# A change to a kernel

A Trainium2 kernel in raw Bass. Each change is traced through the code before it is run; then its result is given, and at the end why.

## The inputs

From the reference program:

~~~python
D_MODEL = 1024
BATCH = 1
SEQ = 1024
DEPTH = 1
DEC_BATCH = 1
DEC_SEQ = 512
PAST_LEN = 128
D_S5 = D_MODEL // 2
S5_GROUP = 16
S5_GROUPS = D_S5 // S5_GROUP
S5_STATE = 64
N_DIR = 2
D_CONV = D_MODEL // 2
CONV_WIDTH = 3
N_MEM = 256
XATTN_HEADS = 4
XATTN_HEAD_DIM = D_MODEL // XATTN_HEADS
D_FF = -(-8 * D_MODEL // (3 * 256)) * 256
N_GATES = 2
D_IN = D_S5 + 3 * D_CONV + N_GATES * D_MODEL
EPS = 1e-6
DT_MIN = 1e-3
DT_MAX = 1e-1
kernel_name = "hybrid_s5_shortconv_memxattn_encoder"
~~~

The reference program's inputs, by name, type and shape:

~~~text
x_prompt: float32 [1, 1024, 1024]
x_sample: float32 [1, 512, 1024]
mem_prompt: float32 [1, 256, 1024]
mem_sample: float32 [1, 256, 1024]
norm_mix_g: float32 [1, 1024]
w_in: float32 [1, 1024, 4096]
b_gate: float32 [1, 2048]
s5_a_re: float32 [1, 2, 32, 64]
s5_a_im: float32 [1, 2, 32, 64]
s5_log_dt: float32 [1, 2, 32]
s5_b_re: float32 [1, 2, 32, 64, 16]
s5_b_im: float32 [1, 2, 32, 64, 16]
s5_c_re: float32 [1, 2, 32, 16, 64]
s5_c_im: float32 [1, 2, 32, 16, 64]
s5_d: float32 [1, 512]
w_glu_a: float32 [1, 512, 1024]
w_glu_b: float32 [1, 512, 1024]
conv_w: float32 [1, 3, 512]
w_conv_out: float32 [1, 512, 1024]
w_o: float32 [1, 1024, 1024]
norm_xattn_g: float32 [1, 1024]
norm_mem_g: float32 [1, 1024]
w_q: float32 [1, 1024, 1024]
w_kv: float32 [1, 1024, 2048]
w_xo: float32 [1, 1024, 1024]
norm_ffn_g: float32 [1, 1024]
w_gate_up: float32 [1, 1024, 5632]
w_down: float32 [1, 2816, 1024]
norm_final_g: float32 [1024]
~~~

## The kernel

This version passes the check below. Parts that the changes do not touch are left out, as marked.

~~~python
import math
import concourse.bass as bass
from concourse import mybir
F32 = mybir.dt.float32
F32R = mybir.dt.float32r
I32 = mybir.dt.int32
ALU = mybir.AluOpType
ACT = mybir.ActivationFunctionType
AX = mybir.AxisListType
P = 128
D = 1024
KT = D // P
T_PROMPT, T_SAMPLE = 1024, 512
T = T_PROMPT + T_SAMPLE
BLK = 512
NB = T // BLK
# ... lines 17 to 19 left out
DH = 512
HT = DH // P
# ... lines 22 to 25 left out
GROUPS, GP, NS = 32, 16, 64
GD = 2 * GROUPS
C = 8
NC = T // C
NCP, NCS = T_PROMPT // C, T_SAMPLE // C
PAIRS = (NC + 4) // 2
SLOT_S = NCP + 2
LAGS = 2 * C - 1
NPOW = C + 1
SLOTW = 1024
RING = 6
STAGES = [("kv", 16, 1), ("u", 4, 3), ("conv", 12, 3), ("co", 4, 6), ("gate", 16, 3), ("glu", 8, 6),
          ("wo", 8, 3), ("q", 8, 3), ("xo", 16, 2)]
SLOT0, RES0 = {}, {}
_n = _q = 0
for _name, _slots, _per in STAGES:
    SLOT0[_name], RES0[_name] = _n, _q
# ... lines 43 to 46 left out
GRP, HB = T // 2, T // 4
RINGF, RAWS = 6, 3
G_STEPS = FT
G_ENTRIES, G_RAWS = 7 * FT + 4 * CHUNKS, 6 * CHUNKS
PAIR0 = 14
SIDE = 2
# ... lines 53 to 58 stand in the diff
PRODUCTS = ((0, B11), (1, T2), (0, B21), (1, T3), (2, T1), (3, T4), (2, B22))
LOG2E = 1.4426950408889634
LN2_HI, LN2_LO = 0.693359375, -2.12194440e-4
QUAD = 4
WROW = 20 * GP
SCAN_STEPS = NCP
ROUND = 12582912.0
TWO_PI = (6.28125, 0.0019350051879882812, 3.0199159819185e-07)
class Count:
# ... lines 68 to 74 left out
    def enter(self, i, each):
        self.base, self.each, self.raised = self.n, each, 0
        self.n = self.base + i * each
# ... lines 78 to 80 left out
def build(nc, io, scratch):
# ... lines 82 to 94 left out
    ident = keep("ident", [P])
# ... lines 96 to 104 left out
    s5d = keep("s5d", [GROUPS])
# ... lines 106 to 111 left out
    def at(name, kb, shape, dt=F32):
        assert w0 + kb * K + 4 * math.prod(shape) <= nc.sbuf_usable_end, name
        return nc.alloc_sbuf_tensor_at(name, [P] + shape, dt, offset=w0 + int(kb * K))
# ... lines 115 to 124 left out
    NT0 = at("NT0", 86, [BLK])
    PA = at("PA", 88, [16, GD])
    BX, BY, CX, CY, BBX, BBY = (at(n, 36 + 2 * i, [GROUPS, GP]) for i, n in
# ... lines 128 to 131 left out
    TB = at("TB", 76, [2, 4 * NPOW * GP])
    TC = at("TC", 80.5, [2, 4 * NPOW * GP])
    TX = at("TX", 85, [4 * NPOW * GP])
    UB = at("UB", 48, [2, C, NC])
    CIN = at("CIN", 0, [HT, 2, T], F32R)
    XC = at("XC", 48, [T + 1])
    Z = at("Z", 54.25, [T + 3])
    TT = at("TT", 60.5, [2, BLK])
    COS = at("COS", 73, [2, T])
    H = at("H", 0, [PAIRS, GD, 2])
# ... lines 142 to 155 stand in the diff
    COL = [at(f"COL{n}", kb, [T]) for n, kb in enumerate((0, 24))]
    SB = at("SB", 85, [T])
    HR = at("HR", 0, [KT, T])
    SQ2 = at("SQ2", 48, [2, T])
    ACC2 = at("ACC2", 82, [T])
    NT = at("NT", 88, [BLK])
# ... lines 162 to 164 left out
    VL = at("VL", 56, [2, 2, 4, P])
    PB = at("PB", 64, [2, 4, NMEM])
    PT = at("PT", 72, [2, 2, BLK])
    QL = at("QL", 80, [2, 2, BLK])
    def low(name, kb, shape, dt=F32):
# ... lines 170 to 176 stand in the diff
    AF = low("AF", 84, [2, 2, GRP], F32R)
    RINGS = (96, 104, 112, 100, 108, 116)
    EH = [low(f"EH{n}", kb, [BLK], F32R) for n, kb in enumerate(RINGS)]
    EL = [low(f"EL{n}", kb + 2, [BLK], F32R) for n, kb in enumerate(RINGS)]
    SW = [at(f"SW{n}", 48 + 2 * n, [BLK]) for n in range(4)]
# ... lines 182 to 187 left out
    FSQ = low("FSQ", 0, [2, KT, HB])
    FACC = low("FACC", 24, [2, HB])
    ON = [low(f"ON{g}", 48 * g, [2, KT, GRP], F32R) for g in range(2)]
    SQX = at("SQX", 72, [2, GRP])
    XT1, XT4, XB22 = (at(n, 75 + 6 * i, [HT, HB]) for i, n in enumerate(("XT1", "XT4", "XB22")))
# ... lines 193 to 195 left out
    XD = nc.dram_tensor("scratch_XD", (7, 2, P, HT, HB), F32).ap()
    U_d, CO_d, G_d, V_d, W_d, BB_d, L_d, M_d, Y_d, KV_d, Q_d = (
# ... lines 198 to 201 left out
    PS = [nc.alloc_psum_tensor(f"bank{i}", [P, BLK], F32) for i in range(8)]
    sem = {}
    def S(name):
        if name not in sem:
            sem[name] = nc.alloc_semaphore(name)
        return sem[name]
# ... lines 208 to 210 left out
    whi, wlo = S("weights_hi"), S("weights_lo")
    res, evac = S("results"), S("evacuated")
    def loop(eng, times):
        return eng.Fori(0, times)
    block = nc.Block()
    block.__enter__()
    def zcols(b):
        return slice(b * BLK + (b == 2), (b + 1) * BLK + (b == 2))
    def blk(b):
        return slice(b * BLK, (b + 1) * BLK)
    def bank(q):
        return PS[(q - RES0["u"]) % RING]
    def key_bank(n):
        return PS[n % 4]
    def states_of(g, slot, n, odd):
        pairs = slice((slot + 1 + odd) // 2, (slot + 1 + odd) // 2 + n // 2)
# ... lines 227 to 232 stand in the diff
        return PS[6 + b if j == XO_SLOTS - 1 else 2 * (j % 3) + b][:, 0:HB]
    def sums_bank(b):
        return PS[6 + b % 2]
    def gcol(g, b):
        return slice(g * GRP + b * HB, g * GRP + (b + 1) * HB)
    def acol(b):
        return slice(b * HB, (b + 1) * HB)
# ... lines 240 to 243 left out
    def operand(kind, rg, ru):
        gate, up = raw_tile(rg), raw_tile(ru)
        return (gate[:, 0:BLK], SW[1][:], gate[:, BLK:], SW[2][:], SW[0][:], up[:, BLK:], SW[3][:])[kind]
    def down_operand(m, rd):
        return RAW[(rd + m // 2) % RAWS][:, m % 2 * BLK:(m % 2 + 1) * BLK]
    def one(a, i):
        return a[:, i] if isinstance(i, int) else a[:, bass.ds(i, 1)].rearrange(
            {3: "p o a -> p (o a)", 4: "p o a b -> p (o a) b"}[len(a.shape)])
    def tile_of(a, i):
        return a[i] if isinstance(i, int) else a[bass.ds(i, 1)].rearrange("o p t -> p (o t)")
    @block.sync
    def _(sp):
        def weights(n, parity, i=0):
            if not (isinstance(i, int) and n + 2 * i < 2):
                sp.wait_ge(wlo, n - 1 + 2 * i)
# ... lines 259 to 270 left out
        sp.dma_start(s5d[0:GP, :], io["s5_d"]).then_inc(S("consts_in"), 16)
# ... lines 272 to 298 left out
        for j in range(4):
            weights(SLOT0["u"] + j + 2, j % 2)
            sp.wait_ge(evac, RES0["u"] + NB * (j + 1))
            sp.dma_start(U_d[j * P:(j + 1) * P], UB[:, j % 2]).then_inc(S(f"u_stored{j % 2}"), 16)
        with loop(nc.sync, 6) as i:
            for par in range(2):
                weights(SLOT0["conv"] + par + 2, par, i)
        u_rows = U_d.rearrange("(g p) s c -> p s g c", p=GP)
        def load_v(it, par):
            g = bass.ds(2 * it, 2)
            sp.dma_start(VN[:, par], V_d[:, g, :, :].rearrange("p g d c -> p (g d) c")).then_inc(S(f"s5a_in{par}"), 16)
        def load_w(it, par):
            g = bass.ds(2 * it, 2)
            sp.dma_start(WK[:, par].rearrange("p (g d) c -> p g d c", d=2),
                         W_d[:, g, :].rearrange("p g (d c) -> p g d c", d=2)[:, :, :, 0:P]
                         ).then_inc(S(f"s5a_in{par}"), 16)
            sp.dma_start(BBL[:, par].rearrange("p (d g) c -> p d g c", d=2),
# ... lines 316 to 328 stand in the diff
                sp.wait_ge(S("bb_stored"), 32)
                for par in range(2):
                    load_v(par, par)
                    load_w(par, par)
# ... lines 333 to 365 stand in the diff
                sp.wait_ge(S("gate_made"), 2 * NB * i + NB * (par + 1))
# ... lines 367 to 388 stand in the diff
                sp.wait_ge(S("merged_lo"), NB * (j - 1))
            for dst, src in ((COL[b][:], CO_d[j]), (G2L[:, b], G_d[KT + j]), (G1L[:, b], G_d[j])):
                sp.dma_start(dst, src).then_inc(S(f"glu_in{b}"), 16)
        glu_loads(0)
        for j in range(KT):
            weights(SLOT0["glu"] + j + 2, j % 2)
# ... lines 395 to 405 left out
        with loop(nc.sync, 3) as i:
# ... lines 407 to 423 left out
        for par in range(2):
# ... lines 425 to 433 left out
        for par in range(2):
# ... lines 435 to 442 left out
        def xo_weights(j):
            sp.wait_ge(wlo, SLOT0["xo"] + j - 1)
            sp.dma_start(WR[:, j % 2, :], io["W_all"][SLOT0["xo"] + j % KT]).then_inc(raw[j % 2], 16)
        def raw_load(r, slot, used):
            if used is not None:
                sp.wait_ge(S("entry_lo"), used)
            sp.dma_start(raw_tile(r)[:], io["W_all"][slot]).then_inc(S(f"raw{r % RAWS}"), 16)
# ... lines 450 to 461 left out
        for g in range(2):
# ... lines 463 to 477 left out
            if g == 0:
                raw_load(r + G_RAWS, FFN_W, n + G_ENTRIES - 5)
                raw_load(r + G_RAWS + 1, FFN_W + 1, n + G_ENTRIES - 2)
                for m in range(4, 7):
                    sp.wait_ge(S(f"staged_out{m % 3}"), staged_count(HT - 1, m))
# ... lines 483 to 497 left out
    def _(pool):
        step = Count(S("pool_step"))
        def then(ins):
            step.up(ins)
            pool.wait_ge(step.sem, step.n)
        def tt(out, a, b, op):
            then(nc.gpsimd.tensor_tensor(out, a, b, op))
# ... lines 505 to 507 left out
        for par in range(2):
# ... lines 509 to 532 left out
        for d in range(2):
# ... lines 534 to 553 left out
            with loop(nc.gpsimd, 4) as i:
                step.enter(i, 8)
                for par in range(2):
# ... lines 557 to 569 left out
                    nc.gpsimd.tensor_tensor(v, v, cut(TX, C), ALU.add).then_inc(S("tables_made"), 1)
                    pool.wait_ge(S("tables_made"), made + 1)
# ... lines 572 to 578 left out
                    nc.gpsimd.tensor_tensor(w, w, cut(TX, NPOW), ALU.add).then_inc(S("tables_made"), 1)
                    pool.wait_ge(S("tables_made"), made + 2)
# ... lines 581 to 596 left out
    def _(pe):
        def product(out, w, x, first, last, onto=False):
# ... lines 599 to 604 left out
        def xin(k, b):
            return XN[:, 0, k, blk(b)], XN[:, 1, k, blk(b)]
        def dense(q, i, each, par, tiles, ins):
            for r, (cols, b) in enumerate((t, b) for t in tiles for b in range(NB)):
                pe.wait_ge(evac, q + r - RING + 1 + each * i)
                for k, c in enumerate(cols):
                    last = product(bank(q + r)[:], wts(par, c), ins(k, b), k == 0, k == len(cols) - 1)
                last.then_inc(res, 1)
        def last_pair(name, norm):
            q = RES0[name] + NB * (KT - 2)
            pe.wait_ge(wlo, SLOT0[name] + KT - 1)
            dense(q, 0, 0, 0, K8, xin)
            q += NB
            pe.wait_ge(wlo, SLOT0[name] + KT)
# ... lines 619 to 627 left out
        def slots(name, times, tiles, ins, first=0):
            per = NB * len(tiles)
            with nc.tensor.Fori(first, times) as i:
                for par in range(2):
                    pe.wait_ge(wlo, SLOT0[name] + par + 1 + 2 * i)
                    dense(RES0[name] + per * par, i, 2 * per, par, tiles, ins)
        K8 = [list(range(KT))]
        K4 = [list(range(HT)), list(range(HT, 2 * HT))]
        def first_pair(name, ready, norm=None):
            q = RES0[name]
            pe.wait_ge(wlo, SLOT0[name] + 1)
            pe.wait_ge(evac, q - 4 if name == "u" else q + NB - RING)
            for k in range(KT):
                pe.wait_ge(*ready(k))
                for b in range(NB):
                    last = product(bank(q + b)[:], wts(0, k), xin(k, b), k == 0, k == KT - 1)
# ... lines 644 to 647 left out
            pe.wait_ge(wlo, SLOT0[name] + 2)
            q += NB
            for b in range(NB):
                pe.wait_ge(evac, q + b - RING + 1)
                for k in range(KT):
                    last = product(bank(q + b)[:], wts(1, k), xin(k, b), k == 0, k == KT - 1)
                last.then_inc(res, 1)
                if norm is not None and b == 0:
                    sums(norm, ACC2, range(2, NB))
        def first_half_pair(name, ready, ins):
            q = RES0[name]
# ... lines 659 to 666 stand in the diff
            pe.wait_ge(wlo, SLOT0[name] + 2)
            dense(q + 2 * NB, 0, 0, 1, K4, ins)
        def sums(norm, acc, blocks=range(NB)):
            if norm:
                pe.wait_ge(S("squares_added"), KT * norm)
            else:
                pe.wait_ge(S("x_acc"), KT)
            for b in blocks:
                if b == 2 and norm < 3:
                    pe.wait_ge(S("rms"), NB * norm + 1)
                nc.tensor.matmul(sums_bank(b)[:], ones[:], acc[:, blk(b)], start=True, stop=True
                                 ).then_inc(S("sums"), 1)
        def key(n):
            pe.wait_ge(wlo, n + 1)
# ... lines 681 to 687 left out
        def value(half, j):
            par = j % 2
            pe.wait_ge(wlo, KT + 4 * half + j + 1)
# ... lines 691 to 716 left out
        for b in range(NB):
            nc.tensor.matmul(PS[b][:], ones[:], ACC[:, blk(b)], start=True, stop=True).then_inc(S("sums"), 1)
        for j in range(1, 4):
            value(1, j)
        pe.wait_ge(S("rms"), NB)
        first_pair("u", lambda k: (S("x_lo"), k + 1))
# ... lines 723 to 732 stand in the diff
                pe.wait_ge(S(f"s5a_in{par}"), 48 * (i + 1))
                for j in range(4):
                    last = nc.tensor.transpose(PS[par][:, j * P:(j + 1) * P], VN[:, par, j, :], ident[:])
                last.then_inc(S("v_turned"), 1)
                if not isinstance(i, int):
                    pe.wait_ge(S("lags_staged"), it - 1)
                for g in range(2):
                    out = PS[6 + par][0:GP, g * LAGS * GP:(g + 1) * LAGS * GP]
                    bf, bb = BBL[:, par, g], BBL[:, par, 2 + g]
                    kf, kb = WK[:, par, 2 * g], WK[:, par, 2 * g + 1]
                    z = (C - 1) * GP
                    nc.tensor.matmul(out[:, z:z + GP], bb, kb[:, z:], start=True, stop=False)
                    nc.tensor.matmul(out[:, z:z + GP], bf, kf[:, 0:GP], start=False, stop=True)
                    nc.tensor.matmul(out[:, 0:z], bb, kb[:, 0:z], start=True, stop=True)
                    last = nc.tensor.matmul(out[:, z + GP:], bf, kf[:, GP:], start=True, stop=True)
                last.then_inc(S("lags"), 1)
                pe.wait_ge(S("v_staged"), it + 1)
# ... lines 750 to 755 stand in the diff
                                            u, start=True, stop=True)
                last.then_inc(S("states_fwd"), 1)
                for g in range(2):
                    u = one(U, 2 * it + g)
                    out = PS[4 + par][:, g * NC:(g + 1) * NC]
                    w = VT[:, par, (2 * g + 1) * P:(2 * g + 2) * P]
                    last = nc.tensor.matmul(out, w, u, start=True, stop=True)
                last.then_inc(S("states_bwd"), 1)
        s5a(0)
# ... lines 765 to 782 stand in the diff
                        o = out[:, c0:c0 + n]
                        h = H[:, slot // 2:(slot + n) // 2, d * GROUPS + QUAD * q + g, :]
                        last = nc.tensor.matmul((o[:, ::-1] if d else o).rearrange("p (s t) -> p s t", t=2),
                                                WO[q][:, g, d, :], h, start=False, stop=d == 0 and c0 > 0)
                if g % 2:
# ... lines 788 to 794 stand in the diff
        last_pair("wo", 1)
        first_pair("q", lambda k: (S("hn_lo"), k + 1), 1)
        slots("q", 4, K8, xin, first=1)
        pe.wait_ge(evac, RES0["xo"] - NB)
        def scores(n):
# ... lines 800 to 802 left out
            par, mem = n % 2, slice(b * BLK // T_PROMPT * NMEM, (b * BLK // T_PROMPT + 1) * NMEM)
# ... lines 804 to 847 left out
        for n in range(HEADS * NB):
# ... lines 849 to 851 left out
            else:
                if n == HEADS * NB - 2:
                    pe.wait_ge(wlo, SLOT0["xo"] + 1)
# ... lines 855 to 862 left out
        for j in range(1, XO_SLOTS):
# ... lines 864 to 869 left out
            pe.wait_ge(wlo, SLOT0["xo"] + j + 1)
# ... lines 871 to 879 left out
        def ffn_step(n, p, s, g, first=False, side=False):
# ... lines 881 to 968 left out
    def _(act):
        def copy(out, in_, scale=1.0):
            return nc.scalar.activation(out, in_, ACT.Copy, scale=scale)
        def hi(m, q, i=0, each=0, di=1):
# ... lines 973 to 975 left out
            copy(WHI[:, par, :], WR[:, par, :]).then_inc(whi, 1)
# ... lines 977 to 980 left out
        def roots(norm):
            for b in range(NB):
                act.wait_ge(S("sums"), NB * norm + b + 1)
                root(RB[:, blk(b)], sums_bank(b)[:]).then_inc(S("root"), 1)
# ... lines 985 to 988 left out
        def x_tile(k):
            act.wait_ge(S(f"x_in{k % 4}"), 16 * (k // 4 + 1))
            copy(XN[:, 0, k, :], XS[k % 4][:], gains[:, 0, k:k + 1]).then_inc(S("x_hi"), 1)
# ... lines 992 to 996 left out
        copy(WHI[:, 0, :], WR[:, 0, :]).then_inc(whi, 1)
        act.wait_ge(S("gains_in"), 16)
        for k in range(KT):
            if k % 2 == 0:
                act.wait_ge(S(f"mem_in{k // 2}"), 16)
            copy(MN[:, 0, k, :], MEM[:, k, :], gains[:, 1, k:k + 1]).then_inc(S("mem_hi"), 1)
        act.wait_ge(raw[1], 16)
        copy(WHI[:, 1, :], WR[:, 1, :]).then_inc(whi, 1)
# ... lines 1005 to 1015 left out
        for n in range(3, 2 * KT):
# ... lines 1017 to 1023 left out
            if n == KT + 5:
                for b in range(NB):
                    act.wait_ge(S("sums"), b + 1)
                    root(RB[:, blk(b)], PS[b][:]).then_inc(S("root"), 1)
# ... lines 1028 to 1031 left out
        with loop(nc.scalar, 2) as i:
            for par in range(2):
                act.wait_ge(S(f"kv_stored{par}"), 128 * i)
            for jj in range(2):
                j = 2 * i + jj
                for part in range(3):
# ... lines 1038 to 1044 left out
                    if part == 2:
                        if jj == 1:
                            act.wait_ge(S("tables_made"), 32 * i)
                        for b in range(NB):
                            n = NB * jj + b
                            act.wait_ge(S("cin"), n + 1 + 2 * NB * i)
                            apart()
                            copy(one(CIN, j)[:, 0, blk(b)], TT[:, n % 2, :]).then_inc(S("cin_hi"), 1)
# ... lines 1053 to 1055 left out
        def states_away(it, src, d, signal):
            src = src[:, 0:2 * NC].rearrange("p (g c) -> p g c", g=2)
            for slot, n, c in ((0, NCP, 0), (SLOT_S, NCS, NCP)):
                for odd in range(2):
                    dst = states_of(d * GROUPS + 2 * it, slot, n, odd)
                    copy(dst, src[:, :, c + odd:c + n:2]).then_inc(signal, 1)
        def s5a(i):
            for par in range(2):
                it = 2 * i + par
                act.wait_ge(S("v_turned"), it + 1)
                if not isinstance(i, int):
                    act.wait_ge(S("states_bwd"), it - 1)
                copy(VT[:, par, :], PS[par][:]).then_inc(S("v_staged"), 1)
                act.wait_ge(S("states_fwd"), it + 1)
                apart()
                states_away(it, PS[2 + par], 0, S("h_fwd"))
# ... lines 1072 to 1075 left out
        def gate(i):
            for par in range(2):
                hi_pair("gate", i, NB, par)
                act.wait_ge(S("gate_stored"), 32 * i + 16 * par)
                copy(bcol[:, par:par + 1], bgate[:, bass.ds(2 * i + par, 1)]).then_inc(S("bias"), 1)
                act.wait_ge(S("bias"), 2 * i + par + 1)
                for b in range(NB):
                    n = NB * par + b
                    act.wait_ge(evac, RES0["gate"] + n + 1 + 2 * NB * i)
                    nc.scalar.activation(GS[:, blk(b)], TG[:, n % 2, :], ACT.Sigmoid, bias=bcol[:, par:par + 1]
                                         ).then_inc(S("gate_made"), 1)
        for par in range(2):
            act.wait_ge(S(f"lags_stored{par}"), 128)
        with loop(nc.scalar, 8) as i:
            gate(i)
        def y_split(k):
            act.wait_ge(S(f"y_in{k}"), 128)
            if k == 1:
                act.wait_ge(S("gate_stored"), 16 * 2 * KT)
            copy(y_part(0, k).rearrange("p (c t) -> p c t", t=C), YL[:, k].rearrange("p t c -> p c t")
# ... lines 1096 to 1109 stand in the diff
                hi_pair("glu", i, 6, par)
                for b in range(NB):
                    act.wait_ge(evac, RES0["glu"] + 6 * par + b + 1 + 12 * i)
                    nc.scalar.activation(SB[:, blk(b)], SB[:, blk(b)], ACT.Sigmoid).then_inc(S("glu_gate"), 1)
                if isinstance(i, int) and par:
                    act.wait_ge(res, RES0["glu"] + 6 * KT)
                for b in range(NB):
                    act.wait_ge(S("merged"), NB * par + b + 1 + 2 * NB * i)
                    apart()
                    copy(one(XN[:, 0], j)[:, blk(b)], SB[:, blk(b)]).then_inc(S("merged_hi"), 1)
        with loop(nc.scalar, 3) as i:
            glu(i)
        glu(3)
# ... lines 1123 to 1144 left out
        def split_residual(name, norm):
            gain = gains[:, norm + 1, :]
            for k in range(KT):
# ... lines 1148 to 1152 left out
                copy(XN[:, 0, k, :], HR[:, k, :], gain[:, k:k + 1]).then_inc(S("hn_hi"), 1)
# ... lines 1154 to 1175 left out
        for n in range(HEADS * NB):
# ... lines 1177 to 1184 left out
            copy(PT[:, n % 2, 1, :], PS[5][:]).then_inc(S("pt_staged"), 1)
# ... lines 1186 to 1192 left out
        def entry_hi(n, p, src):
            copy(EH[p][:], src).then_inc(S("entry_hi"), 1)
# ... lines 1195 to 1205 left out
        def act_hi(s, kk, b):
            act.wait_ge(S("acts"), 2 * s + b + 1)
            copy(AF[:, 0, kk, acol(b)], (UP1, UP2)[b][:]).then_inc(S("act_hi"), 1)
        def ffn_step(n, p, s, odd, rg, ru, follow, rd, ng, nu, i, fresh=False, side=None, roots=None, close=False):
            for j in range(7):
# ... lines 1211 to 1215 left out
                if j == 0:
                    if not (isinstance(s, int) and s == 0):
                        act.wait_ge(S("summed"), 5 * s - 3)
                    copy(S1T[:], PS[0][:, 0:HB]).then_inc(S("first_kept"), 1)
# ... lines 1220 to 1253 left out
        def staged_hi(a, m, f, made):
# ... lines 1255 to 1259 left out
            copy(SH[m % 3][:], SF[f][:]).then_inc(S("staged_hi"), 1)
# ... lines 1261 to 1273 left out
        def x_hi(j):
            act.wait_ge(S("x_made"), (1, 6, 7, 5, 3, 8, 4)[j])
            copy(XH[j][:], (XF[0], XF[1], XF[2], XF[3], XT1, XT4, XB22)[j][:]).then_inc(S("x_high"), 1)
        def side_square(g, k):
            if g and k == 0:
                for m in range(4, 7):
                    act.wait_ge(S(f"staged_out{m % 3}"), staged_count(HT - 1, m))
# ... lines 1281 to 1291 left out
        for j in range(XO_SLOTS):
# ... lines 1293 to 1305 left out
            if j == 14:
                x_hi(2)
                x_hi(3)
                act.wait_ge(wlo, SLOT0["xo"] + XO_SLOTS - 1)
                next_hi(0, 0, 0, 0, 0, 1, 0)
            if j == 15:
# ... lines 1312 to 1314 left out
                act.wait_ge(wlo, SLOT0["xo"] + XO_SLOTS)
# ... lines 1316 to 1355 left out
    def _(dve):
        step = Count(S("vector_step"))
        def then(ins):
            step.up(ins)
            dve.wait_ge(step.sem, step.n)
        V = nc.vector
        def tt(out, a, b, op):
            then(V.tensor_tensor(out, a, b, op))
# ... lines 1364 to 1366 left out
        def lo(m, di_i=0):
            par = m % 2
            dve.wait_ge(whi, m + 1 + di_i)
            V.tensor_tensor(WLO[:, par, :], WR[:, par, :], WHI[:, par, :].bitcast(F32), ALU.subtract
                            ).then_inc(wlo, 1)
# ... lines 1372 to 1379 left out
        def reciprocals(norm):
            for b in range(NB):
                dve.wait_ge(S("root"), NB * norm + b + 1)
                newton(RB[:, blk(b)], sums_bank(b)[:], NT if norm else NT0).then_inc(S("rms"), 1)
# ... lines 1384 to 1441 left out
        def mem_sum(k):
            dve.wait_ge(S("mem_sq"), k + 1)
            if k:
                dve.wait_ge(S("mem_acc"), k)
                V.tensor_tensor(MACC[:], MACC[:], MSQ[:, k % 2, :], ALU.add).then_inc(S("mem_acc"), 1)
# ... lines 1447 to 1453 left out
        def values_out(half):
            for m in range(M2 // P):
                n = KT + 4 * half + m
                dve.wait_ge(res, KT + 4 * (half + 1))
                if half:
                    dve.wait_ge(S(f"kv_stored{n % 2}"), 16 * (KT // 2 + 2))
                V.tensor_scalar(VVS[:, m, :], PS[4 * half + m][:], rcol[:, m:m + 1], None, ALU.mult).then_inc(evac, 1)
        def x_tile(k):
# ... lines 1462 to 1466 left out
            if k:
                dve.wait_ge(S("x_acc"), k)
                V.tensor_tensor(ACC[:], ACC[:], SQ[:, k % 2, :], ALU.add).then_inc(S("x_acc"), 1)
# ... lines 1470 to 1493 left out
        for n in range(3, 2 * KT):
# ... lines 1495 to 1512 left out
            if n == KT + 6:
                for b in range(NB):
                    dve.wait_ge(S("root"), b + 1)
                    newton(RB[:, blk(b)], PS[b][:], NT0).then_inc(S("rms"), 1)
# ... lines 1517 to 1521 left out
        for par in range(2):
            dve.wait_ge(S(f"kv_stored{par}"), 128)
        for j in range(4):
            lo(SLOT0["u"] + j + 1)
            if j >= 2:
                dve.wait_ge(S(f"u_stored{j % 2}"), 16)
            for b in range(NB):
                src = take(RES0["u"] + NB * j + b)
                V.tensor_tensor(UB[:, j % 2, :, b * 64:(b + 1) * 64].rearrange("p s c -> p c s"),
                                src.rearrange("p (c s) -> p c s", s=C),
                                RB[:, blk(b)].rearrange("p (c s) -> p c s", s=C), ALU.mult).then_inc(evac, 1)
        for par in range(2):
            dve.wait_ge(S(f"u_stored{par}"), 32)
        for col in (0, T_PROMPT + 1, T + 2):
            step.up(V.memset(Z[:, col:col + 1], 0.0))
        dve.wait_ge(step.sem, step.n)
        with loop(V, 2) as i:
            step.enter(i, 2)
            for jj in range(2):
# ... lines 1541 to 1558 left out
                for w, z in ((0, 0), (2, 2)):
                    then(V.scalar_tensor_tensor(out=XC[:], in0=Z[:, z:z + T + 1], scalar=tap[:, w:w + 1],
                                                in1=XC[:], op0=ALU.mult, op1=ALU.add)) if w == 0 else \
                        V.scalar_tensor_tensor(out=XC[:], in0=Z[:, z:z + T + 1], scalar=tap[:, w:w + 1],
                                               in1=XC[:], op0=ALU.mult, op1=ALU.add).then_inc(S("conv"), 1)
                dve.wait_ge(S("conv"), jj + 1 + 2 * i)
                def cin_lo(b):
                    n = NB * jj + b
                    dve.wait_ge(S("cin_hi"), n + 1 + 2 * NB * i)
                    rest(one(CIN, j)[:, 1, blk(b)], TT[:, n % 2, :], one(CIN, j)[:, 0, blk(b)]
                         ).then_inc(S("cin_lo"), 1)
                for b in range(NB):
                    n = NB * jj + b
                    src = take(q + 6 + b, i, each)
                    if b == 2:
                        dve.wait_ge(S("cin_lo"), n - 1 + 2 * NB * i)
                    V.tensor_tensor(TT[:, n % 2, :], src, RB[:, blk(b)], ALU.mult
                                    ).then_inc(evac, 1)
                    dve.wait_ge(evac, q + 7 + b + each * i)
                    V.tensor_tensor(TT[:, n % 2, :], TT[:, n % 2, :], XC[:, zcols(b)], ALU.mult
                                    ).then_inc(S("cin"), 1)
                    if b:
                        cin_lo(b - 1)
                cin_lo(NB - 1)
            step.leave(2)
        def conv_out(i):
            for par in range(2):
                lo(SLOT0["co"] + par + 1, 2 * i)
                for e in range(2):
                    dve.wait_ge(S(f"co_stored{e}"), 32 * i + 16 * par)
                    for b in range(NB):
                        V.tensor_copy(COS[:, e, blk(b)], take(RES0["co"] + 6 * par + 3 * e + b, i, 12)
                                      ).then_inc(evac, 1)
        dve.wait_ge(S("tables_made"), 32)
        for par in range(2):
# ... lines 1594 to 1605 stand in the diff
                dve.wait_ge(S("lags"), it + 1)
# ... lines 1607 to 1614 stand in the diff
                    for odd in range(2):
# ... lines 1616 to 1622 stand in the diff
        dve.wait_ge(S("h_bwd"), 64)
        scan = Count(S("scan"))
        def advance(pair, step, both):
            def seqs(s, p0=0, p1=P):
                a = H[p0:p1, bass.ds(pair + s // 2, SLOT_S // 2 + 1 if both else 1), :, s % 2]
                return a[:, ::SLOT_S // 2, :] if both else a
            n = 2 if both else 1
            def wide(a, p0=0, p1=P):
                return a[p0:p1].unsqueeze(1).to_broadcast([p1 - p0, n, GD])
            half = P // 2
            nxt = seqs(step + 1)
            scan.up(V.tensor_tensor(S1[:, 0:n, :], seqs(step), wide(LR), ALU.mult))
            real = scan.n
            scan.up(V.tensor_tensor(S2[0:half, 0:n, :], seqs(step, half, P), wide(LI, half, P), ALU.mult))
            scan.up(V.tensor_tensor(S2[half:P, 0:n, :], seqs(step, 0, half), wide(LI, 0, half), ALU.mult))
            dve.wait_ge(scan.sem, real)
            scan.up(V.tensor_tensor(nxt, nxt, S1[:, 0:n, :], ALU.add))
            dve.wait_ge(scan.sem, scan.n)
            scan.up(V.tensor_tensor(nxt, nxt, S2[:, 0:n, :], ALU.add))
            dve.wait_ge(scan.sem, scan.n)
        def gates(i, both, pair, steps):
            for par in range(2):
                lo(SLOT0["gate"] + par + 1, 2 * i)
                for b in range(NB):
                    n = NB * par + b
                    src = take(RES0["gate"] + n, i, 2 * NB)
                    if both != "first" or n >= 2:
                        dve.wait_ge(S("gate_made"), n - 1 + 2 * NB * i)
                    V.tensor_tensor(TG[:, n % 2, :], src, RB[:, blk(b)], ALU.mult).then_inc(evac, 1)
                for s in range(steps[par]):
                    advance(pair, steps[0] * par + s, both is not False)
        gates(0, "first", 0, (8, 8))
        with V.Fori(1, 4) as i:
            scan.enter(i - 1, 80)
            gates(i, True, 8 * i, (8, 8))
            scan.leave(3)
        with V.Fori(4, 7) as i:
            scan.enter(i - 4, 90)
            gates(i, False, 9 * i - 4, (9, 9))
# ... lines 1662 to 1673 stand in the diff
                q = RES0["glu"] + 6 * par
                lo(SLOT0["glu"] + par + 1, 2 * i)
                dve.wait_ge(S("merged_lo"), NB * par + 2 * NB * i)
                for b in range(NB):
                    V.tensor_copy(SB[:, blk(b)], take(q + b, i, 12)).then_inc(evac, 1)
                def merged_lo(b):
                    n = NB * par + b
                    dve.wait_ge(S("merged_hi"), n + 1 + 2 * NB * i)
                    rest(one(XN[:, 1], j)[:, blk(b)], SB[:, blk(b)], one(XN[:, 0], j)[:, blk(b)]
                         ).then_inc(S("merged_lo"), 1)
                for b in range(NB):
# ... lines 1685 to 1687 left out
                    V.tensor_tensor(SB[:, blk(b)], src, SB[:, blk(b)], ALU.mult).then_inc(evac, 1)
                    dve.wait_ge(evac, q + NB + b + 1 + 12 * i)
                    dve.wait_ge(S(f"glu_in{par}"), 48 * (i + 1))
                    tt(SB[:, blk(b)], SB[:, blk(b)], G1L[:, par, blk(b)], ALU.mult)
                    dve.wait_ge(S("gated_conv"), j + 1)
                    V.tensor_tensor(SB[:, blk(b)], SB[:, blk(b)], G2L[:, par, blk(b)], ALU.add
# ... lines 1694 to 1702 left out
        def add_squares(norm, k, sq):
            dve.wait_ge(S("squares"), KT * (norm - 1) + k + 1)
            dve.wait_ge(S("squares_added"), KT * (norm - 1) + k)
            V.tensor_tensor(ACC2[:], ACC2[:], sq, ALU.add).then_inc(S("squares_added"), 1)
        def residual(name, norm, first):
            def pair(i):
                for par in range(2):
# ... lines 1710 to 1713 left out
                    for b in range(NB):
                        src = take(RES0[name] + NB * par + b, i, 2 * NB)
                        h = one(HR, j)[:, blk(b)]
                        V.tensor_tensor(h, src, XR[:, par, blk(b)] if first else h, ALU.add).then_inc(evac, 1)
# ... lines 1718 to 1723 left out
            def last(j):
                for b in range(NB):
# ... lines 1726 to 1729 left out
                    V.tensor_tensor(h, src, XR[:, j % 2, blk(b)] if first else h, ALU.add).then_inc(evac, 1)
# ... lines 1731 to 1762 left out
        def maxima(n):
            par = n % 2
            for half in range(2):
                dve.wait_ge(S("scores"), 2 * n + half + 1)
# ... lines 1767 to 1799 left out
        def entry_lo(n, p, src):
            dve.wait_ge(S("entry_hi"), n + 1)
            V.tensor_tensor(EL[p][:], src, EH[p][:].bitcast(F32), ALU.subtract).then_inc(S("entry_lo"), 1)
        def combine_two(s, rg, ru, i):
            gate, up = raw_tile(rg), raw_tile(ru)
            dve.wait_ge(S(f"raw{ru % RAWS}"), raw_count(ru, i))
            V.tensor_tensor(SW[0][:], up[:, 0:BLK], up[:, BLK:], ALU.add).then_inc(S("combined"), 1)
            dve.wait_ge(S(f"raw{rg % RAWS}"), raw_count(rg, i))
            dve.wait_ge(S("combined"), 4 * s + 1)
            V.tensor_tensor(SW[1][:], SW[0][:], gate[:, 0:BLK], ALU.subtract).then_inc(S("combined"), 1)
        def combine_rest(s, rg, ru):
            gate, up = raw_tile(rg), raw_tile(ru)
            V.tensor_tensor(SW[2][:], gate[:, 0:BLK], up[:, 0:BLK], ALU.subtract).then_inc(S("combined"), 1)
            dve.wait_ge(S("combined"), 4 * s + 2)
            V.tensor_tensor(SW[3][:], gate[:, BLK:], SW[1][:], ALU.subtract).then_inc(S("combined"), 1)
        def next_lo(kind, n, p, s, rg, ru, i):
            entry_lo(n, p, operand(kind, rg, ru))
        def with_first(out, bk, kept, made, j, s):
            dve.wait_ge(S("products"), 7 * s + j + 1)
            dve.wait_ge(*made)
            V.tensor_tensor(out[:], PS[bk][:, 0:HB], kept[:], ALU.add).then_inc(S("summed"), 1)
        def gated(s, b):
            dve.wait_ge(S("silu"), 2 * s + b + 1)
            dve.wait_ge(S("summed"), 5 * s + (4, 3)[b])
            up, gate = (UP1, UP2)[b], (SG1, SG2)[b]
            V.tensor_tensor(up[:], up[:], gate[:], ALU.mult).then_inc(S("acts"), 1)
# ... lines 1826 to 1885 left out
        def down_add(d, g, m):
            for r in range(4):
                dve.wait_ge(S("down_made"), 16 * d + 4 * m + r + 1)
                h = HR[:, 2 * m + r // 2, gcol(g, r % 2)]
                V.tensor_tensor(h, PS[4 + r][:, 0:HB], h, ALU.add).then_inc(S("down_added"), 1)
        def last_add(d, b, k):
            dve.wait_ge(S("down_made"), 16 * d + 8 * b + k + 1)
            h = HR[:, k, gcol(d // CHUNKS, b)]
            V.tensor_tensor(h, PS[2 + (8 * b + k + 2) % RING][:, 0:HB], h, ALU.add).then_inc(S("down_added"), 1)
# ... lines 1895 to 1918 left out
        def side_add(g, k):
            dve.wait_ge(S("side_squares"), KT * g + k + 1)
            if k:
                dve.wait_ge(S("side_added"), KT * g + k)
                V.tensor_tensor(FA[:], FA[:], FS[:], ALU.add).then_inc(S("side_added"), 1)
# ... lines 1924 to 1980 left out
        for j in range(XO_SLOTS):
            if 0 < j < XO_SLOTS - 1:
                lo(SLOT0["xo"] + j + 1)
            if 1 <= j <= KT:
                dve.wait_ge(S("squares"), KT + j)
                dve.wait_ge(S("squares_added"), KT + j - 1)
                V.tensor_tensor(FA[:], FA[:], SQX[:, (j - 1) % 2, :], ALU.add).then_inc(S("squares_added"), 1)
# ... lines 1988 to 2020 left out
            for b in range(2):
                dve.wait_ge(res, RES0["xo"] + 2 * j + b + 1)
                h = HR[:, j % KT, gcol(j // KT, b)]
                V.tensor_tensor(h, xo_bank(j, b), h, ALU.add).then_inc(evac, 1)
# ... lines 2025 to 2056 left out
        def final_add(b, k):
            dve.wait_ge(S("final_squares"), KT * b + k + 1)
            if k:
                dve.wait_ge(S("final_added"), 7 * b + k)
                V.tensor_tensor(FACC[:, b, :], FACC[:, b, :], FSQ[:, b, k, :], ALU.add).then_inc(S("final_added"), 1)
# ... lines 2062 to 2081 left out
def kernel(**inputs):
# ... lines 2083 to 2094 left out
    co = tiles(a["w_conv_out"][0]).reshape(4, 2, P, 512).transpose(0, 2, 1, 3).reshape(4, P, SLOTW)
    glu = np.concatenate([tiles(a["w_glu_b"][0]), tiles(a["w_glu_a"][0])], 2)
# ... lines 2097 to 2113 left out
    half = np.where(np.arange(P) < P // 2, -1.0, 1.0)
# ... lines 2115 to 2144 left out
~~~

## The check

Each version is built for the chip and then run in the instruction-level simulator with its race detector on. The run must end, and the outputs must be finite and agree with the reference within bounds. A version can fail by a data race, a semaphore race, a deadlock, NaN or inf, wrong values, a read of memory that it has not written, or a refusal by the build. The simulator fills memory that was never written with NaN and refuses most reads of bytes that still belong to an earlier tile.

## Change 1, to the kernel above

~~~diff
--- before.py
+++ after.py
@@ -53,6 +53,7 @@
 STAGE0 = SIDE
 FFN_W = SLOT0["xo"] + KT
 XO_SLOTS = 2 * KT
+Y_SPLITS = (GROUPS // 4, 3 * GROUPS // 8, GROUPS // 2 - 1)
 B11, T2, B21, T3, T1, T4, B22 = range(7)
 STAGED = (T1, B11, T3, B22, T2, B21, T4)
 OPIECES = (((0, 0, BLK, 0),), ((0, BLK, GRP, 0), (1, 0, 2 * BLK - GRP, GRP - BLK)), ((1, 2 * BLK - GRP, GRP, 0),))
@@ -142,14 +143,13 @@
     U = at("U", 49, [GROUPS, NC])
     VT = at("VT", 73, [2, 4 * P])
     LL = at("LL", 79, [2, 2, LAGS * GP])
-    DM = at("DM", 83, [GROUPS, GP])
     VN = at("VN", 85, [2, 4, P])
     WK = at("WK", 89, [2, 4, P])
     BBL = at("BBL", 93, [2, 4, GP])
     S1, S2 = at("S1", 91, [2, GD]), at("S2", 92, [2, GD])
     TG = at("TG", 73, [2, BLK])
     GS = at("GS", 77, [T])
-    WO, ML = [at("WO0", 83, [QUAD, 2, P])], [at("ML0", 87, [QUAD, P])]
+    WO, ML = [at("WO0", 83, [QUAD, 2, P])], [at(f"ML{q}", 87 + 2 * q, [QUAD, P]) for q in range(2)]
     YHL = at("YHL", 0, [2, HT, T], F32R)
     YH1 = at("YH1", 73, [2, T], F32R)
     G1L, G2L = at("G1L", 48, [2, T]), at("G2L", 60, [2, T])
@@ -170,7 +170,7 @@
         return nc.alloc_sbuf_tensor_at(name, [P] + shape, dt, offset=base + int(kb * K))
     YL = low("YL", 0, [HT, C, NC])
     WO += [low(f"WO{q}", 42 + 6 * q, [QUAD, 2, P]) for q in range(1, GROUPS // QUAD)]
-    ML += [low(f"ML{q}", 46 + 6 * q, [QUAD, P]) for q in range(1, GROUPS // QUAD)]
+    ML += [low(f"ML{q}", 46 + 6 * q, [QUAD, P]) for q in range(2, GROUPS // QUAD)]
     XH = [low(f"XH{n}", 12 * n, [HT, HB], F32R) for n in range(7)]
     XL = [low(f"XL{n}", 12 * n + 6, [HT, HB], F32R) for n in range(7)]
     XF = [low(f"XF{n}", 12 * n + 6, [HT, HB]) for n in range(7)]
@@ -227,6 +227,10 @@
         return H[:, pairs, bass.ds(g, 2), 1 - odd].rearrange("p s g -> p g s")
     def y_part(low, k):
         return YHL[:, low, k] if k > 1 else YH1[:, low] if k else XN[:, low, KT - 1]
+    def y_block(a, b):
+        return a[:, blk(b)].rearrange("p (c t) -> p c t", t=C)
+    def yl_block(b):
+        return YL[:, HT - 1, :, b * BLK // C:(b + 1) * BLK // C].rearrange("p t c -> p c t")
     def s5b_in(q):
         return S(f"s5b_in{q // 2 + 1 if q > 1 else q}")
     def xo_bank(j, b):
@@ -316,13 +320,6 @@
                          BB_d[:, :, g, :].rearrange("d p g c -> p d g c")).then_inc(S(f"s5a_in{par}"), 16)
         for j in range(4):
             weights(SLOT0["co"] + j + 2, j % 2)
-            if j == 0:
-                sp.wait_ge(S("cin_lo"), NB * HT)
-                sp.wait_ge(S("tables_made"), 32)
-                for par in range(2):
-                    sp.wait_ge(S(f"u_stored{par}"), 32)
-                for s in range(C):
-                    sp.dma_start(U[GP * s:GP * (s + 1)], u_rows[:, s]).then_inc(S("u_in"), 16)
             if j == 2:
                 for par in range(2):
                     sp.wait_ge(S(f"tables_stored{par}"), 2 * 4 * 32)
@@ -333,33 +330,48 @@
             for e in range(2):
                 sp.wait_ge(evac, RES0["co"] + 6 * j + 3 * (e + 1))
                 sp.dma_start(CO_d[2 * j + e], COS[:, e, :]).then_inc(S(f"co_stored{e}"), 16)
-        def s5a(i, last=False):
+            if j == 0:
+                sp.wait_ge(S("cin_lo"), NB * HT)
+                sp.wait_ge(S("tables_made"), 32)
+                for par in range(2):
+                    sp.wait_ge(S(f"u_stored{par}"), 32)
+            if j < 2:
+                for s in range(4 * j, 4 * j + 4):
+                    sp.dma_start(U[GP * s:GP * (s + 1)], u_rows[:, s]).then_inc(S("u_in"), 16)
+        def s5a_loads(it, par):
+            sp.wait_ge(S("v_turned"), it + 1)
+            load_v(it + 2, par)
+            sp.wait_ge(S("lags"), it + 1)
+            load_w(it + 2, par)
+        def store_lags(it, par):
+            sp.wait_ge(S("lags_staged"), it + 1)
+            sp.dma_start(L_d[:, bass.ds(2 * it, 2), :], LL[0:GP, par].rearrange("p a b -> p a b")
+                         ).then_inc(S(f"lags_stored{par}"), 16)
+        for par in range(2):
+            s5a_loads(par, par)
+        for par in range(2):
+            store_lags(par, par)
+        with nc.sync.Fori(1, 7) as i:
             for par in range(2):
-                it = 2 * i + par
-                if not last:
-                    sp.wait_ge(S("v_turned"), it + 1)
-                    load_v(it + 2, par)
-                    sp.wait_ge(S("lags"), it + 1)
-                    load_w(it + 2, par)
-                sp.wait_ge(S("lags_staged"), it + 1)
-                sp.dma_start(L_d[:, bass.ds(2 * it, 2), :], LL[0:GP, par].rearrange("p a b -> p a b")
-                             ).then_inc(S(f"lags_stored{par}"), 16)
-        with loop(nc.sync, 7) as i:
-            s5a(i)
-        s5a(7, last=True)
+                s5a_loads(2 * i + par, par)
+                store_lags(2 * i + par, par)
+        for par in range(2):
+            store_lags(14 + par, par)
         for par in range(2):
             sp.wait_ge(S(f"lags_stored{par}"), 8 * 16)
         for s in range(C):
             sp.dma_start(M_d[GP * s:GP * (s + 1)],
                          L_d[:, :, (C - 1 - s) * GP:(C - 1 - s) * GP + P]).then_inc(S("m_stored"), 16)
-        def s5b_loads(q):
-            g = slice(QUAD * q, QUAD * (q + 1))
-            sp.dma_start(WO[q][:].rearrange("p g d c -> p g (d c)"), W_d[:, g, GP:GP + 2 * P]
-                         ).then_inc(s5b_in(q), 16)
-            sp.dma_start(ML[q][:], M_d[:, g, :]).then_inc(s5b_in(q), 16)
+        def load_wo(q):
+            sp.dma_start(WO[q][:].rearrange("p g d c -> p g (d c)"),
+                         W_d[:, QUAD * q:QUAD * (q + 1), GP:GP + 2 * P]).then_inc(s5b_in(q), 16)
+        def load_ml(q):
+            sp.dma_start(ML[q][:], M_d[:, QUAD * q:QUAD * (q + 1), :]).then_inc(s5b_in(q), 16)
         sp.wait_ge(S("m_stored"), 128)
         sp.wait_ge(S("states_bwd"), 16)
-        s5b_loads(0)
+        load_wo(0)
+        for q in range(2):
+            load_ml(q)
         with loop(nc.sync, 8) as i:
             for par in range(2):
                 weights(SLOT0["gate"] + par + 2, par, i)
@@ -367,22 +379,18 @@
                 sp.dma_start(tile_of(G_d, 2 * i + par), GS[:]).then_inc(S("gate_stored"), 16)
         sp.wait_ge(res, RES0["glu"])
         for q in range(1, GROUPS // QUAD):
-            s5b_loads(q)
+            load_wo(q)
+            if q > 1:
+                load_ml(q)
         sp.wait_ge(S("gate_stored"), 16 * 2 * KT)
         y_rows = Y_d.rearrange("(t p) g c -> g p t c", p=GP)
         def load_y(q):
             k, half = q // 2, q % 2
-            sp.wait_ge(S(f"y_stored{k}"), 16 * (half + 1))
+            sp.wait_ge(S(f"y_stored{q % 4}"), 16 * (q // 4 + 1))
             for g in range(4 * half, 4 * half + 4):
                 sp.dma_start(YL[GP * g:GP * (g + 1), k], y_rows[8 * k + g]).then_inc(S(f"y_in{k}"), 16)
-        quads = GROUPS // QUAD
-        for q in range(quads):
-            if q:
-                load_y(q - 1)
-            sp.wait_ge(S("y_made"), 2 * (q + 1))
-            g = slice(QUAD * q, QUAD * (q + 1))
-            sp.dma_start(Y_d[:, g, :], U[:, g, :]).then_inc(S(f"y_stored{q // 2}"), 16)
-        load_y(quads - 1)
+        for q in range(GROUPS // QUAD):
+            load_y(q)
         def glu_loads(j):
             b = j % 2
             if j >= 2:
@@ -659,8 +667,13 @@
             pe.wait_ge(wlo, SLOT0[name] + 1)
             pe.wait_ge(evac, q)
             for k in range(HT):
-                pe.wait_ge(*ready(k))
+                if k < HT - 1:
+                    pe.wait_ge(*ready(k, NB - 1 if name == "co" else 0))
                 for n in range(2 * NB):
+                    if k == HT - 1 and n < NB:
+                        pe.wait_ge(*ready(k, n))
+                    if k == 0 and name == "glu" and n == 4:
+                        pe.wait_ge(S("y_made"), GROUPS // 2)
                     last = product(bank(q + n)[:], wts(0, n // NB * HT + k), ins(k, n % NB), k == 0, k == HT - 1)
                     if k == HT - 1:
                         last.then_inc(res, 1)
@@ -723,10 +736,9 @@
         slots("u", 2, K8, xin, first=1)
         slots("conv", 6, K8, xin)
         cin = lambda k, b: (CIN[:, k, 0, blk(b)], CIN[:, k, 1, blk(b)])
-        first_half_pair("co", lambda k: (S("cin_lo"), NB * (k + 1)), cin)
+        first_half_pair("co", lambda k, b: (S("cin_lo"), NB * k + 1 + b), cin)
         slots("co", 2, K4, cin, first=1)
-        pe.wait_ge(evac, RES0["gate"])
-        pe.wait_ge(S("u_in"), 128)
+        pe.wait_ge(evac, RES0["gate"] - 5)
         def s5a(i):
             for par in range(2):
                 it = 2 * i + par
@@ -750,6 +762,9 @@
                 if not isinstance(i, int):
                     pe.wait_ge(S("h_fwd"), 4 * (it - 1))
                     pe.wait_ge(S("h_bwd"), 4 * (it - 1))
+                elif par == 0:
+                    pe.wait_ge(S("u_in"), 128)
+                    pe.wait_ge(evac, RES0["gate"])
                 for g in range(2):
                     u = one(U, 2 * it + g)
                     last = nc.tensor.matmul(PS[2 + par][:, g * NC:(g + 1) * NC], VT[:, par, 2 * g * P:(2 * g + 1) * P],
@@ -765,18 +780,24 @@
         with nc.tensor.Fori(1, 8) as i:
             s5a(i)
         pe.wait_ge(S("v_staged"), 16)
+        pe.wait_ge(S("h_fwd"), 60)
+        pe.wait_ge(wlo, SLOT0["gate"] + 1)
+        dense(RES0["gate"], 0, 0, 0, K8, xin)
         pe.wait_ge(S("h_fwd"), 64)
         pe.wait_ge(S("h_bwd"), 64)
-        slots("gate", 8, K8, xin)
-        pe.wait_ge(evac, RES0["glu"])
+        pe.wait_ge(wlo, SLOT0["gate"] + 2)
+        dense(RES0["gate"] + NB, 0, 0, 1, K8, xin)
+        slots("gate", 8, K8, xin, first=1)
         pe.wait_ge(S("scan"), SCAN_STEPS * 5)
         for q in range(GROUPS // QUAD):
             pe.wait_ge(s5b_in(q), 64 if q > 1 else 32)
             for g in range(QUAD):
                 it = 2 * q + g // 2
+                if g % 2 == 0 and it == 2:
+                    pe.wait_ge(evac, RES0["glu"])
                 if g % 2 == 0 and it >= 4:
                     pe.wait_ge(S("y_made"), it - 3)
-                out = PS[4 + it % 4][:, g % 2 * NC:(g % 2 + 1) * NC]
+                out = PS[4 + (it + 2) % 4][:, g % 2 * NC:(g % 2 + 1) * NC]
                 nc.tensor.matmul(out, ML[q][:, g, :], U[:, QUAD * q + g, :], start=True, stop=False)
                 for d in (1, 0):
                     for c0, n, slot in ((0, NCP, 0), (NCP, NCS, SLOT_S)):
@@ -788,7 +809,7 @@
                     last.then_inc(S("s5_out"), 1)
         yin = lambda k, b: (y_part(0, k)[:, blk(b)], y_part(1, k)[:, blk(b)])
         pe.wait_ge(S("y_made"), GROUPS // 2 - 2)
-        first_half_pair("glu", lambda k: (S("y_lo"), k + 1), yin)
+        first_half_pair("glu", lambda k, b: (S("y_lo"), k + 1 + b), yin)
         slots("glu", 4, K4, yin, first=1)
         first_pair("wo", lambda k: (S("merged_lo"), NB * (k + 1)))
         slots("wo", 3, K8, xin, first=1)
@@ -1096,14 +1117,17 @@
                  ).then_inc(S("y_hi"), 1)
         for it in range(GROUPS // 2):
             act.wait_ge(S("s5_out"), it + 1)
-            nc.scalar.activation(U[:, 2 * it:2 * it + 2, :], PS[4 + it % 4][:, 0:2 * NC].rearrange(
+            nc.scalar.activation(U[:, 2 * it:2 * it + 2, :], PS[4 + (it + 2) % 4][:, 0:2 * NC].rearrange(
                 "p (g c) -> p g c", g=2), ACT.Gelu_apprx_tanh).then_inc(S("y_made"), 1)
-            if it == GROUPS // 4:
-                y_split(0)
-            if it == 3 * GROUPS // 8:
-                y_split(1)
-        for k in range(2, HT):
-            y_split(k)
+            if it % 2:
+                act.wait_ge(S("y_made"), it + 1)
+                g = slice(QUAD * (it // 2), QUAD * (it // 2 + 1))
+                act.dma_start(Y_d[:, g, :], U[:, g, :]).then_inc(S(f"y_stored{it // 2 % 4}"), 16)
+            if it in Y_SPLITS:
+                y_split(Y_SPLITS.index(it))
+        act.wait_ge(S(f"y_in{HT - 1}"), 128)
+        for b in range(NB):
+            copy(y_block(y_part(0, HT - 1), b), yl_block(b)).then_inc(S("y_hi"), 1)
         def glu(i):
             for par in range(2):
                 j = 2 * i + par
@@ -1594,12 +1618,10 @@
             dve.wait_ge(S(f"tables_stored{par}"), 2 * 4 * 32)
         with loop(V, 2) as i:
             conv_out(i)
+        for slot in (0, SLOT_S):
+            then(V.memset(H[:, slot // 2, :, 0], 0.0))
         for e in range(2):
             dve.wait_ge(S(f"co_stored{e}"), 64)
-        tt(DM[0:GP], ident[0:GP, 0:GP].unsqueeze(1).to_broadcast([GP, GROUPS, GP]),
-           s5d[0:GP, :].unsqueeze(2).to_broadcast([GP, GROUPS, GP]), ALU.mult)
-        for slot in (0, SLOT_S):
-            then(V.memset(H[:, slot // 2, :, 0], 0.0))
         def s5a(i):
             for par in range(2):
                 it = 2 * i + par
@@ -1607,8 +1629,13 @@
                 dve.wait_ge(S(f"lags_stored{par}"), 16 * i)
                 then(V.tensor_copy(LL[0:GP, par], PS[6 + par][0:GP, 0:2 * LAGS * GP].rearrange(
                     "p (g l) -> p g l", g=2)))
-                lag0 = LL[0:GP, par, :, (C - 1) * GP:C * GP]
-                V.tensor_tensor(lag0, lag0, DM[0:GP, bass.ds(2 * it, 2), :], ALU.add).then_inc(S("lags_staged"), 1)
+                def skip(g):
+                    lag0 = LL[0:GP, par, g, (C - 1) * GP:C * GP]
+                    return V.scalar_tensor_tensor(out=lag0, in0=ident[0:GP, 0:GP],
+                                                  scalar=s5d[0:GP, bass.ds(2 * it + g, 1)], in1=lag0,
+                                                  op0=ALU.mult, op1=ALU.add)
+                then(skip(0))
+                skip(1).then_inc(S("lags_staged"), 1)
                 dve.wait_ge(S("states_bwd"), it + 1)
                 src = PS[4 + par][:, 0:2 * NC].rearrange("p (g c) -> p g c", g=2)
                 for slot, n, c in ((0, NCP, 0), (SLOT_S, NCS, NCP)):
@@ -1616,7 +1643,7 @@
                         dst = states_of(GROUPS + 2 * it, slot, n, odd)
                         V.tensor_copy(dst, src[:, :, c:c + n][:, :, ::-1][:, :, odd::2]).then_inc(S("h_bwd"), 1)
         with loop(V, 8) as i:
-            step.enter(i, 2)
+            step.enter(i, 4)
             s5a(i)
             step.leave(8)
         dve.wait_ge(S("h_fwd"), 64)
@@ -1662,12 +1689,16 @@
             scan.leave(3)
         gates(7, False, (SCAN_STEPS - 10) // 2, (10, 0))
         assert scan.n == 5 * SCAN_STEPS
-        for k in range(HT):
+        for k in range(HT - 1):
             dve.wait_ge(S("y_hi"), k + 1)
             V.tensor_tensor(y_part(1, k).rearrange("p (c t) -> p c t", t=C),
                             YL[:, k].rearrange("p t c -> p c t"),
                             y_part(0, k).rearrange("p (c t) -> p c t", t=C).bitcast(F32), ALU.subtract
                             ).then_inc(S("y_lo"), 1)
+        for b in range(NB):
+            dve.wait_ge(S("y_hi"), HT + b)
+            V.tensor_tensor(y_block(y_part(1, HT - 1), b), yl_block(b),
+                            y_block(y_part(0, HT - 1), b).bitcast(F32), ALU.subtract).then_inc(S("y_lo"), 1)
         def glu(i):
             for par in range(2):
                 j = 2 * i + par
~~~

### Trace

1. The diff in order:
   - `Y_SPLITS` is added.
   - `DM` goes, and `ML1` moves to kb 89.
   - `y_block` and `yl_block` are added.
   - SP: U loads move behind the CO stores, s5a is peeled, ML1 loads early, and Y stores leave SP.
   - `first_half_pair` waits per block.
   - PE: s5a starts at `evac, RES0["gate"] - 5`, the first gate slots are peeled, and s5b banks rotate by two.
   - ACT issues the Y stores and splits the last y tile by blocks.
   - DVE: H memsets move up, the skip term is fused into `scalar_tensor_tensor`, `step.enter(i, 4)` replaces 2, and the y_lo tail goes by blocks.

2. Space at 73 to 95 KiB. WO0 is 4·2·128·4 = 4096 B (83–87), ML0 2048 B (87–89), ML1 89–91, and S1 starts at 91. ML1 lies on WK (89–93). Does its load overwrite WK while PE reads it? SP first waits `m_stored` 128, behind `lags_stored`, `lags_staged` and `lags` 16, so every WK matmul has ended. SB (85–91) is written by DVE only after glu results, which PE issues after all s5b matmuls. ML1 is clear.

3. `s5b_in(1)` receives 16 from ML1 early and 16 from WO1 later, and PE waits 32. q = 0 gets WO0 and ML0, 32. Pairs above still get four DMAs, 64. The counts agree.

4. U loads. Four at j = 0 and four at j = 1 give `u_in` 128. The waits on `cin_lo`, `tables_made` and `u_stored` moved with them and still stand first. U's first PE read is the forward-state matmul, now behind `u_in` 128 in the `elif par == 0` branch for i = 0.

5. PE's earlier s5a start. With the stage sizes, and RES0 as their running sum, gate begins at 72 past u. The last six co results therefore use banks 0..5, the first of them bank 0. `evac >= RES0["gate"] - 5` says bank 0 is empty, and it = 0 transposes into PS[0]; the lags use PS[6]. PS[2], PS[4] and then PS[1] come after `evac, RES0["gate"]`. Banks are safe.

6. VT (73–77) lies on COS[0] (73–79). ACT copies VT after `v_turned`, which can now come before DVE finishes COS[0]. What holds ACT? The printed s5a has no `co_stored` wait. The old PE waits did not cover the last CO_d store reading COS[0] either, so the race-free earlier version needs an ACT wait on that store; lines 1072 to 1075 are left out. A wait for all of `co_stored0` also covers the DVE writes, because SP issues that store after `evac`. This rests on an unprinted line and shows no fault.

7. SP s5a. First trip: `s5a_loads(0,0)` and `(1,1)` need `v_turned` 1, 2 and `lags` 1, 2. PE at i = 0 needs no `lags_staged` for either, so no cycle forms. Then `store_lags` 0 and 1. Fori 1..6 loads up to 13 + 2 = 15 and stores 2..13; 14 and 15 follow. `lags_stored` reaches 128 per parity. DVE at i = 1 waits 16, which the early stores give. `load_w` still follows `lags`, and `load_v` follows `v_turned`.

8. The memsets of H before `co_stored`. H (0–49) lies on CIN. The last evacuation of co on DVE waits for PE's last co result, so CIN has been read. COS is elsewhere. LL (79–82.75), on COS[1], is still written after both `co_stored` waits.

9. Skip term. `then(copy)` and `then(skip(0))` twice per trip make 4, matching `step.enter(i, 4)`; `skip(1)` raises `lags_staged`. Can `lags_staged` rise before `skip(0)` lands? DVE waits on it through `then`. Each column index is 2·it + g, 0 to 31, and the value ident·s5d + lag0 is the old one. All inputs start at partition 0, so the quadrants agree. The `scalar` is a `[16, 1]` operand at a register-held offset. The gate code copies `bgate` into `bcol` before using it as a bias, which raises the question whether such an offset is accepted. The Trainium skill's VectorE page allows a `[P, 1]` pointer scalar but does not say how a register address is treated. This stays a build risk, without a printed line against it.

10. Gate peel. The first dense uses banks 0, 1, 2. `v_staged` 16 frees 0 and 1, and `h_fwd` 60 covers it = 14, which used PS[2]. The second uses 3, 4, 5 after `h_fwd` and `h_bwd` 64. Gate slot 0's low part was made by the last `lo` of `conv_out`; slot 1's is made first in `gates(0)`, before any take. `first=1` continues with i = 1..7. No cycle.

11. s5b banks. it 0, 1, 2, 3 → PS 6, 7, 4, 5. The first two avoid gate's banks; it = 2 waits `evac, RES0["glu"]`; from it = 4 `y_made >= it - 3` frees the reused bank, and ACT reads with the same index. it 14 and 15 sit in 4 and 5. In glu, n = 4 at k = 0 waits `y_made` 16 before touching bank 4, so n = 0..3 use banks 0..3 safely.

12. Y stores on ACT. Each waits `y_made` it + 1, so the Gelu results have landed. Four semaphores serve eight stores: could q = 4's increments meet SP's wait for q = 0? q = 4 is issued at it = 9, after `y_split(0)` at it = 8 waited `y_in0` 128, which needs SP past `y_stored0` and `y_stored1`. q = 6 and 7 come at 13 and 15, after `y_split(1)` at 12 waited `y_in1`. No intermediate count is ambiguous, as the skill's DMA page demands for in-flight transfers sharing a semaphore.

13. Deadlock among them: y_in0 needs it ≤ 3, y_in1 it ≤ 7, y_in2 it ≤ 11, and y_in3 all sixteen; every split comes later. `y_split(2)` at it = 15 overwrites H (12–18) after `s5_out` 16, the last H read. `glu_loads(0)` follows all eight `y_stored` waits before G1L and G2L overwrite U.

14. Last tile. `y_hi` goes 1, 2, 3, then 4, 5, 6; DVE waits 1..3 and `HT + b` = 4..6. `y_lo` reaches 6 and PE asks k + 1 + b: 1, 2, 3, then 4, 5, 6. Shapes are [P, 64, 8] on both sides. For co, k < 3 asks 3k + 3 and k = 3 asks 10, 11, 12; `cin_lo` rises per block in that order.

15. Every printed count, bank and overlay closes. The riskiest new access is ACT's second use of each `y_stored` semaphore, closed by `act.wait_ge(S(f"y_in{k}"), 128)` in `y_split`. The dynamic pointer scalar and the unprinted ACT wait over COS remain as doubts. The forecast is a pass.

Verdict before the run: it passes the check (chance of passing: 66 in 100).

### Result

The version passed the check. It also gave the right result on a Trainium2 chip.

## Why change 1 passed

A near version failed with a semaphore race:

~~~text
SemaphoreRace: SP (I-579) waits for semaphore $148 y_stored0 >= 16, which can be met by Activation (I-13412) (incremented it to 16) and also by Activation (I-13418) (incremented it to 32): on hardware the wait may pass after either.
~~~

From that version to this one:

~~~diff
--- before.py
+++ after.py
@@ -387,5 +387,5 @@
         def load_y(q):
             k, half = q // 2, q % 2
-            sp.wait_ge(S(f"y_stored{k}"), 16 * (half + 1))
+            sp.wait_ge(S(f"y_stored{q % 4}"), 16 * (q // 4 + 1))
             for g in range(4 * half, 4 * half + 4):
                 sp.dma_start(YL[GP * g:GP * (g + 1), k], y_rows[8 * k + g]).then_inc(S(f"y_in{k}"), 16)
@@ -1123,5 +1123,5 @@
                 act.wait_ge(S("y_made"), it + 1)
                 g = slice(QUAD * (it // 2), QUAD * (it // 2 + 1))
-                act.dma_start(Y_d[:, g, :], U[:, g, :]).then_inc(S(f"y_stored{it // 4}"), 16)
+                act.dma_start(Y_d[:, g, :], U[:, g, :]).then_inc(S(f"y_stored{it // 2 % 4}"), 16)
             if it in Y_SPLITS:
                 y_split(Y_SPLITS.index(it))
~~~

The place most easily broken is the Y stores' move to ACT's queue, which takes them off the queue that waits for them. In the near version `y_stored{it // 4}` put stores q = 0 (it = 1) and q = 1 (it = 3) on `y_stored0`. Nothing before the second store made ACT wait until SP had passed its first wait on `y_stored0`, or until the first store had completed, so `y_stored0 >= 16` could be met by either. The message names that wait and both Activation increments, to 16 and to 32; matching them to q = 0 and q = 1 is likely, from the code.

Here `y_stored{it // 2 % 4}` pairs q with q + 4. The second use starts at it = 9, 11, 13 and 15. At it = 8, `y_split(0)` runs `act.wait_ge(S(f"y_in{k}"), 128)`. Eight loads of 16 make that count, and SP issues them only after passing its first waits on `y_stored0` and `y_stored1`. At it = 12, `y_split(1)` covers `y_stored2` and `y_stored3` likewise.

The message applies the checker's rule: where DMA stores raise one semaphore by 16 each, an increment that a `>=` wait does not count must be ordered after that wait or after the increments that the wait counts. The DMA page of the Trainium skill gives the hardware ground: each store's increment is up to 16 separate completions, and two DMAs in flight on one semaphore can fill each other's count.

The trace in hindsight. The forecast was right. Step 12 decided it: it asked whether q = 4 could meet SP's wait for q = 0 and closed that with `y_in0` 128. It left out q = 5 at it = 11, which the same wait covers. Recounted: gate lies 72 results past u, so it starts at bank 0; `y_hi` goes to 6; `h_fwd` 60 covers it = 14.

Step 6 rests on the left-out lines 1072 to 1075 for the last CO store's read of COS[0]. The pass shows that something orders this on the simulated run, but not which line. Step 9's doubt is settled: the build accepts the `[16, 1]` scalar at a register-held column, and both the check and the chip gave right values.

To carry over. When DMA stores move to another engine's queue, check for each semaphore with several stores that the waiter has provably passed its earlier wait, or the stores which that wait counts have provably completed, before the next store on that semaphore is issued. Name the wait on the issuing engine that proves it.
